# A change to a kernel

A Trainium2 kernel in raw Bass. Each change is traced through the code before it is run; then its result is given, and at the end why.

## The inputs

From the reference program:

~~~python
D_MODEL = 1024
BATCH = 1
SEQ = 512
DEPTH = 1
N_GROUPS = 4
GROUP_WIDTH = D_MODEL // N_GROUPS
HEAD_DIM = 64
GROUP_HEADS = GROUP_WIDTH // HEAD_DIM
CONV_CH = GROUP_WIDTH
CONV_WIDTH = 3
NSA_HEADS = GROUP_HEADS
CMP_LEN = 32
CMP_STRIDE = 16
SLC_LEN = 64
N_SLC = 16
WINDOW = 512
CMP_HIDDEN = GROUP_WIDTH
MLA_HEADS = GROUP_HEADS
Q_LORA = 3 * GROUP_WIDTH // 4
KV_LORA = GROUP_WIDTH // 2
NOPE_DIM = HEAD_DIM
ROPE_DIM = HEAD_DIM // 2
V_DIM = HEAD_DIM
ROPE_THETA = 10000.0
SB_HEADS = GROUP_HEADS
N_BUCKETS = 32
MAX_DISTANCE = 128
D_FF = 4 * D_MODEL
Q_BLOCK = 128
EPS = 1e-6
A_SIZES = [CONV_CH] * 3
NSA_SIZES = [NSA_HEADS * HEAD_DIM] + [HEAD_DIM] * 6 + [3 * NSA_HEADS]
MLA_SIZES = [Q_LORA, KV_LORA, ROPE_DIM]
SB_SIZES = [SB_HEADS * HEAD_DIM] * 3
IN_SIZES = A_SIZES + NSA_SIZES + MLA_SIZES + SB_SIZES
IN_COLS = sum(IN_SIZES)
f32 = jnp.float32
MEM_LEN = 256
HG_HEADS = 4
HG_KEY_DIM = 128
HG_VAL_DIM = 128
HG_KW = HG_HEADS * HG_KEY_DIM
HG_CHUNK = 64
def setup_inputs(seed=0):
    out = dict(first_inputs(seed))
    for name, value in second_inputs(seed + 1).items():
        if name != "x":
            out[name + "_2"] = value
    return out
def setup_inputs(seed=0):
    import zlib
    import numpy as np
    out = dict(_drawn_inputs(seed))
    spreads = {}
    factors = {'conv_b': 6.658,
     'nsa_q_norm': 8.0,
     'nsa_k_norm': 8.0,
     'mla_q_a_norm': 7.111,
     'mla_kv_norm': 5.164,
     'mla_q_norm': 7.855,
     'mla_k_norm': 7.165,
     'out_norm_w': 3.592,
     'norm2_w': 3.543,
     'norm_mix_2': 8.0,
     'lower_bounds_2': 8.0,
     'hg_norm_2': 8.0,
     'attn_sink_2': 8.0,
     'norm_mem_2': 8.0,
     'norm_mem_kv_2': 8.0,
     'norm_ffn_2': 20.468,
     'conv_b_2': 56.433,
     'final_norm_2': 8.039}
    for name, (base, spread) in spreads.items():
        noise = np.random.default_rng([zlib.crc32(name.encode()), seed]).standard_normal(out[name].shape)
        drawn = base * np.exp(spread * noise) if base else spread * noise
        out[name] = __import__('jax').numpy.asarray(drawn.astype(out[name].dtype))
    for name, factor in factors.items():
        out[name] = (out[name] * factor).astype(out[name].dtype)
    return out
~~~

## The kernel

This version passes the check below. Parts that the changes do not touch are left out, as marked.

~~~python
import math
from contextlib import ExitStack
import numpy as np
import concourse.bass as bass
from concourse import mybir
ALU = mybir.AluOpType
ACT = mybir.ActivationFunctionType
AX_X = mybir.AxisListType.X
F32 = mybir.dt.float32
F32R = mybir.dt.float32r
I32 = mybir.dt.int32
U32 = mybir.dt.uint32
P = 128
S = 512
D = 1024
TT = S // P
# ... lines 17 to 22 left out
PAIRS = 2
PART = 1024
N_CMP = 31
# ... lines 26 to 32 left out
def make_consts():
# ... lines 34 to 38 left out
    row, col = np.arange(P)[:, None], np.arange(P)[None, :]
# ... lines 40 to 75 left out
    at, where = 0, {}
# ... lines 77 to 93 left out
def two_blocks(nc, A, out):
    consts, where, _ = make_consts()
    ctx = ExitStack()
    with ctx:
# ... lines 98 to 101 left out
        SHARED = where["suffix"][0]
# ... lines 103 to 108 left out
        for names in (b1_names, b2_names):
            at = SHARED
# ... lines 111 to 120 left out
        col_at, at = {}, 0
# ... lines 122 to 124 left out
        def col(name, i=0, rows=slice(0, P)):
            return col_sb[rows, col_at[name] + i:col_at[name] + i + 1]
# ... lines 127 to 135 left out
        arena = sb("arena", 32 * S)
        strips = sb("strips", 4 * S)
        cmp_bias = sb("cmp_bias", 4 * S)
        sq = sb("sq", 4 * S)
# ... lines 140 to 144 left out
        prob = sb("prob", 2 * S)
        prob_t = sb("prob_t", 2 * S)
        small = sb("small", 64)
        def tile(buf, i, w=S):
            return buf[:, i * w:(i + 1) * w]
# ... lines 150 to 153 left out
        def ar(i, n=1):
            return arena[:, i * S:(i + n) * S]
        bank = [ctx.enter_context(nc.psum_tensor(f"bank{i}", [P, S], F32)) for i in range(8)]
        ident, ones, blk64 = const("ident"), const("ones"), const("blk64")
# ... lines 158 to 184 left out
        taken_dve = sem("taken_dve")
# ... lines 186 to 197 left out
        bias_out = sem("bias_out")
        bias_in = sem("bias_in")
        act_own = sem("act_own")
        dve_own = sem("dve_own")
# ... lines 202 to 205 left out
        blocks_out = sem("blocks_out")
# ... lines 207 to 228 left out
        def link(eng, who, ins):
            own[who][0] += 1
            ins.then_inc(own[who][1], 1)
            eng.wait_ge(own[who][1], own[who][0])
# ... lines 233 to 300 left out
        def part_list(i):
# ... lines 302 to 306 left out
            for cols, c0, src, *base in loads[i]:
                k, c = src.shape[1], src.shape[2]
                at = base[0] if base else 0
# ... lines 310 to 389 left out
        for kv in range(2):
# ... lines 391 to 471 left out
        for n, first in (("qr", 0), ("z", 2), ("v", 6), ("g", 8)):
            for h in range(8 if n == "z" else 4):
                split(f"{n}{h}", f"p{first + h // 2}", (h % 2) * P)
# ... lines 475 to 487 left out
        def taken(eng, name):
            n = tile_at[name]
            who = tiles[n][1]
            eng.wait_ge(taken_act if who == "act" else taken_dve, count(who, n + 1))
# ... lines 492 to 495 left out
        def filled(eng, name):
            eng.wait_ge(tile_filled, tile_at[name] + 1)
            return bank[bank_at[name]]
        def wait_released(eng, i):
            kind, value = released[i]
            eng.wait_ge({"tile": tile_filled, "split": w_split, "cmp": cmp_read}[kind], value)
# ... lines 502 to 510 left out
        def part(buf, name):
# ... lines 512 to 514 left out
            at = (pair_at[name] % PAIRS) * PART
            return buf[:, at:at + KT * cols].rearrange("p (k c) -> p k c", c=cols)
        next_part = {"act": 0, "pool": 0, "dve": w_part_at["wo0"]}
        def round_weights(eng, upto):
            while next_part["act"] <= w_part_at[upto]:
# ... lines 520 to 522 left out
                if name not in LAST_PARTS and pair_at[name] >= PAIRS:
# ... lines 524 to 526 left out
                    else:
                        filled(eng, last)
# ... lines 529 to 553 left out
                nc.gpsimd.tensor_tensor(part(w_low, name), raw_part(name), part(w_high, name).bitcast(F32),
                                        ALU.subtract).then_inc(w_split, 1)
                next_part["pool"] += 1
        AB, AV, AQ, KCVC, KSKW, KS2, KW2 = 0, 2, 4, 6, 7, 8, 9
# ... lines 558 to 568 stand in the diff
        blocks = ar(KCVC)
        misc = ar(MISC)
        hidden = misc[:, 0:128].rearrange("p (a n) -> p a n", n=32)
# ... lines 572 to 582 stand in the diff
            norms.append((src, lhs, rows, width, n, outs))
        lo, hi = slice(0, 64), slice(64, P)
        add_norm("cq", [ar(CQ), ar(CQ + 1)[lo]], [ones, ones[lo]], P, S, 192, [
            (ar(CQ), ar(CQ), col("qa"), (0, P)), (ar(CQ + 1)[lo], ar(CQ + 1)[lo], col("qa", 1, lo), (0, 64))])
# ... lines 587 to 600 stand in the diff
                if (t, h) == ("mq", 3):
                    add_out_norm(0)
# ... lines 603 to 610 stand in the diff
            add_norm(f"r{h}", [ar(h)], [ones], P, S, P, [(ar(h), ar(h), col("hgn", h), (0, P))])
        NORM_BANK = (4, 5)
        OUT_NORM_BANK = {"y1": 7, "y2": 7, "y3": 5}
        def norm_bank(name):
            return bank[OUT_NORM_BANK.get(name, NORM_BANK[norm_at[name] % 2])]
        def norm_squares(eng, name):
# ... lines 617 to 620 left out
            for i, a in enumerate(src):
                r0 = a.shape[0]
                last = nc.scalar.activation(sq[0:r0, (2 * (u % 2) + i) * S:(2 * (u % 2) + i) * S + w], a, ACT.Square)
            last.then_inc(nrm_sq, 1)
        def norm_sums(eng, name):
# ... lines 626 to 630 left out
            for i, a in enumerate(src):
                r0 = a.shape[0]
                at = (2 * (u % 2) + i) * S
                last = nc.tensor.matmul(norm_bank(name)[0:rows, 0:w], lhs[i], sq[0:r0, at:at + w],
# ... lines 635 to 654 left out
        def normed(eng, name):
            eng.wait_ge(nrm_out, norm_at[name] + 1)
        bigs, big_at, split_big_at = [], {}, {}
        def add_big(name, src, dst, gain, w=S):
# ... lines 659 to 673 left out
        def big_square(eng, name, k):
# ... lines 675 to 679 left out
            nc.scalar.activation(sq[:, (n % 2) * S:(n % 2) * S + w], src(k), ACT.Square).then_inc(big_sq, 1)
        def square_sum(eng, k):
            eng.wait_ge(big_sq, k + 1)
            nc.tensor.matmul(bank[BIG_BANK][:, :], ones, tile(sq, k % 2), start=k == 0, stop=k == 7).then_inc(big_add, 1)
# ... lines 684 to 687 left out
        def big_sum(eng, name):
            b = big_at[name]
            w = bigs[b][3]
            for k in range(8):
                n = 8 * b + k
                eng.wait_ge(big_sq, n + 1)
                s_k = sq[:, (n % 2) * S:(n % 2) * S + w]
# ... lines 695 to 731 left out
        def gained_high(eng, name, k, last_tile=None):
# ... lines 733 to 735 left out
            nc.scalar.activation(nt(k)[0], src(k), ACT.Copy, scale=col(gain, k)).then_inc(big_high, 1)
        def gained_low(eng, name, k):
# ... lines 738 to 740 left out
            nc.vector.scalar_tensor_tensor(low, src(k), col(gain, k), high.bitcast(F32), ALU.mult, ALU.subtract)\
                .then_inc(big_out, 1)
        LAST_TILES = ("wo7", "up31", "va", "mx7", "memo7", "u2_21")
        def nt_free(eng, name, k):
            if k == KT - 1:
                filled(eng, name)
# ... lines 747 to 751 left out
        def merge_at(m):
            return (ar(24), ar(25), ar(26), tile(prob, 0), tile(prob, 1), tile(prob_t, 0), tile(prob_t, 1),
                    tile(sq, 1))[m]
# ... lines 755 to 776 left out
        def round_hidden(eng, name, parts, n, before, up, ready=None, then=None):
# ... lines 778 to 792 left out
        units = []
        for hp in range(2):
            for h in (2 * hp, 2 * hp + 1):
                for qt in range(TT):
                    for kind in ("cmp", "slc", "win"):
                        units.append((kind, h, qt))
        N_NSA = len(units)
        for h in range(4):
            for qt in range(TT):
                units.append(("mla", h, qt))
        N_B1 = len(units)
        for h in range(8):
            for qt in range(TT):
                units.append(("gqa", h, qt))
        N_GQA = len(units)
        for h in range(4):
            for qt in range(TT):
                units.append(("mem", h, qt))
        N_ALL = len(units)
# ... lines 812 to 816 left out
        OUT_BANK = (5, 7)
        def score_bank(u):
            if units[u][0] == "mem":
                return bank[MEM_SCORE_BANK[u % 4]]
            return bank[(GQA_SCORE_BANK if units[u][0] == "gqa" else B1_SCORE_BANK)[u % 2]]
        def trans_bank(u):
            return bank[(GQA_TRANS_BANK if units[u][0] == "gqa" else TRANS_BANK)[u % 2]]
# ... lines 824 to 827 left out
        def key_tiles(u):
            kind, h, qt = units[u]
            if kind == "gqa":
                return list(range(max(0, qt - 1), min(TT - 1, qt + 1) + 1))
            if kind == "mem":
                return [0, 1]
            if kind == "cmp":
                return [0]
            return list(range(qt + 1))
        def width(u):
            return N_CMP if units[u][0] == "cmp" else P * len(key_tiles(u))
        def head_rows(h):
# ... lines 840 to 846 stand in the diff
                2 * h if kind == "mem" else h // 2)
        def scores(eng, u):
            kind, h, qt = units[u]
            if kind == "gqa":
                eng.wait_ge(score_sh, u - 1)
                if qt == 0 and h % 2 == 0:
                    eng.wait_ge(rope2, 2 + h // 2)
            elif kind == "mem":
                eng.wait_ge(exp_out, u - 3)
            elif u >= 2:
                eng.wait_ge(exp_out, u - 1)
# ... lines 858 to 869 stand in the diff
                k0 = key_tiles(u)[0] * P
                last = nc.tensor.matmul(b[:, 0:w], ar(QA + h // 2)[:, qs], ar(KA[2 * (h // 4) + h % 2])[:, k0:k0 + w],
                                        start=True, stop=True)
            else:
                for i in range(2):
                    last = nc.tensor.matmul(b[:, 0:w], ar(MEMQ + 2 * h + i)[:, qs], mem_k[:, 2 * h + i, :],
                                            start=i == 0, stop=i == 1)
# ... lines 877 to 884 stand in the diff
            b = score_bank(u)
            nm = nmax[:, u % 4:u % 4 + 1]
            eng.wait_ge(score_mm, u + 1)
            if u >= 4:
                eng.wait_ge(trans_mm, u - 3)
            if kind in ("cmp", "mem"):
# ... lines 891 to 893 left out
            if kind in ("slc", "win"):
                add = strips[:, h * S + (TT - 1 - qt) * P:(h + 1) * S]
            elif kind == "mla":
                add = const("causal")[:, (TT - 1 - qt) * P:S]
            else:
                k0 = (key_tiles(u)[0] - qt + 1) * P
                add = const("band")[:, k0:k0 + w]
            ins = nc.vector.tensor_tensor_reduce(prob_of(u), b[:, 0:w], add, -scale, NO_KEY, ALU.add, ALU.min, nm)
            if kind == "gqa":
# ... lines 903 to 905 left out
        def exps(eng, u):
            kind, h, qt = units[u]
            b = score_bank(u)
            nm, total = nmax[:, u % 4:u % 4 + 1], rsum[:, u % 4:u % 4 + 1]
            eng.wait_ge(score_sh, u + 1)
            if kind in ("cmp", "mem"):
                nc.scalar.activation(prob_of(u), b[:, 0:width(u)], ACT.Exp, bias=nm, scale=SCALE[kind],
                                     accum_out=total).then_inc(exp_out, 1)
                return
            if kind == "gqa":
                nc.scalar.activation(esink[:, u % 4:u % 4 + 1], sink_sb[:, h:h + 1], ACT.Exp, bias=nm)
            nc.scalar.activation(prob_of(u), prob_of(u), ACT.Exp, bias=nm, scale=-1.0,
                                 accum_out=total).then_inc(exp_out, 1)
        def normalise(eng, u):
            kind, h, qt = units[u]
            total, inv = rsum[:, u % 4:u % 4 + 1], rinv[:, u % 4:u % 4 + 1]
            eng.wait_ge(exp_out, u + 1)
            if kind == "cmp":
                link(eng, "dve", nc.vector.tensor_scalar(total, total, 1e-30, None, ALU.max))
            if kind == "gqa":
                link(eng, "dve", nc.vector.tensor_tensor(total, total, esink[:, u % 4:u % 4 + 1], ALU.add))
            link(eng, "dve", nc.vector.reciprocal(inv, total))
            if kind in ("cmp", "slc", "win"):
                g = 12 * qt + 3 * h + ("cmp", "slc", "win").index(kind)
                ins = nc.vector.tensor_scalar(prob_of(u), prob_of(u), inv, gates[:, g:g + 1], ALU.mult, ALU.mult)
            else:
                ins = nc.vector.tensor_scalar(prob_of(u), prob_of(u), inv, None, ALU.mult)
            ins.then_inc(prob_out, 1)
        def turn(eng, u):
            eng.wait_ge(prob_out, u + 1)
# ... lines 936 to 945 stand in the diff
        def copy_turned(eng, u):
# ... lines 947 to 955 stand in the diff
                nc.scalar.activation(dst, src, ACT.Copy).then_inc(trans_act, 1)
        def values(eng, u):
            kind, h, qt = units[u]
            copied(eng, u)
            g = out_group(u)
            if kind == "mem":
                if qt == 0:
                    eng.wait_ge(head_out, g)
                for m in range(2):
                    for i in range(2):
                        last = nc.tensor.matmul(
                            bank[OUT_BANK[m]][:, qt * P:(qt + 1) * P], mem_v[:, i, (2 * h + m) * P:(2 * h + m + 1) * P],
                            prob_t[:, (u % 2) * S + i * P:(u % 2) * S + (i + 1) * P], start=i == 0, stop=i == 1)
                last.then_inc(pv_mm, 1)
# ... lines 970 to 992 stand in the diff
            eng.wait_ge(pv_mm, u + 1)
            g = out_group(u)
            if units[u][0] == "mem":
                for m in range(2):
                    nc.scalar.activation(dst[m], bank[OUT_BANK[m]][:, :], ACT.Copy).then_inc(head_out, 1)
            else:
                nc.scalar.activation(dst, bank[OUT_BANK[g % 2]][:, :], ACT.Copy).then_inc(head_out, 1)
        def attend_pe(eng, u0, u1, ahead_by=3, between=None):
# ... lines 1001 to 1011 left out
        def attend_act(eng, u0, u1, pair_end, between=None):
# ... lines 1013 to 1025 left out
        def attend_dve_early(eng, u0, u1, between=None):
# ... lines 1027 to 1038 left out
        def attend_dve(eng, u0, u1, between=None):
# ... lines 1040 to 1051 left out
        def pair_end_b1(eng, u):
            kind, h, qt = units[u]
            if kind in ("win", "mla") and h % 2 == 1 and qt == TT - 1:
                take_heads(eng, u, yt(2 + h // 2 if kind == "win" else 4 + h // 2))
        ST_W = [S - kt * P for kt in range(TT)]
        ST_AT = [0, 512, 896, 1152]
        def stick(h, kt, which):
            at = (SZ * S) + (h % 2) * 2560 + which * 1280 + ST_AT[kt]
            return arena[:, at:at + ST_W[kt]]
        def stick_scores(eng, h, between=None):
            for kt in range(TT):
# ... lines 1063 to 1065 left out
                r = head_rows(h)
# ... lines 1067 to 1070 left out
        def stick_sums(eng, h, between):
            eng.wait_ge(sb_sp, 4 * h + 4)
            for kt in range(TT):
# ... lines 1074 to 1077 left out
                last = nc.tensor.matmul(b[:, 0:ST_W[kt]], const("suffix"), stick(h, kt, 1), start=True,
                                        stop=kt == TT - 1)
                for later in range(kt + 1, TT):
                    last = nc.tensor.matmul(b[:, (later - kt) * P:ST_W[kt]], ones, stick(h, later, 1), start=False,
                                            stop=later == TT - 1)
                last.then_inc(sb_c, 1)
                between(eng, kt)
        def stick_values(eng, h):
            for kt in range(TT):
                eng.wait_ge(sb_e, 4 * h + kt + 1)
                last = nc.tensor.matmul(bank[OUT_BANK[h // 2]][head_rows(h), kt * P:S],
                                        sv[:, kt, 64 * h:64 * h + 64], stick(h, kt, 0),
                                        start=kt == 0, stop=kt == TT - 1)
            last.then_inc(sb_o, 1)
        def stick_logs(eng, h):
            for kt in range(TT):
# ... lines 1094 to 1122 left out
        def take_stick(eng, hp):
            eng.wait_ge(sb_o, 2 * hp + 2)
            nc.scalar.activation(yt(6 + hp), bank[OUT_BANK[hp]][:, :], ACT.Copy).then_inc(head_out, 1)
        QH, FG, VR, GR, QA = 0, 4, 12, 16, 20
# ... lines 1127 to 1129 left out
        va_flat = ar(29, 3)[:, 0:5 * 64 * TT]
# ... lines 1131 to 1176 left out
        G_KEY = (ar(27), tile(cmp_bias, 3))
        G_SUM = (ar(28), acc[:, :])
        G_X = (ar(29), ar(30), tile(sq, 0), tile(sq, 2))
        N_X = len(G_X)
# ... lines 1181 to 1187 left out
        LEVELS = 7
# ... lines 1189 to 1234 left out
        def rec_end_mul(eng, g):
            eng.wait_ge(end_exp, g + 1)
            q, h = G_QUERY[g % 2], g // 2
            at = P - 1 if g % 2 == 0 else 0
# ... lines 1239 to 1306 left out
        def level_scores(eng, g, i):
            at = 8 * g + i
# ... lines 1309 to 1312 left out
            if at >= 2:
                eng.wait_ge(level_out, at - 1)
            for c in range(TT):
                cs = slice(c * P, (c + 1) * P)
                keys, qs = (G_X[(LEVELS * g + i - 1) % N_X],) * 2 if i else (G_KEY[g % 2], ar(QH + g // 2))
                last = nc.tensor.matmul(bank[at % 2][:, cs], keys[:, cs], qs[:, cs], start=True, stop=True)
            last.then_inc(level_mm, 1)
        def level_keep(eng, g, i):
            at = 8 * g + i
            eng.wait_ge(level_mm, at + 1)
            dst = G_SCORE[g % 2].rearrange("p (c t) -> p c t", t=P)
            src = bank[at % 2][:, :].rearrange("p (c t) -> p c t", t=P)
            if i == 0:
                if g >= 2:
                    eng.wait_ge(rec_mm, g // 2)
                ins = nc.vector.tensor_tensor(dst, src, ident.unsqueeze(1).to_broadcast([P, TT, P]), ALU.mult)
            else:
                eng.wait_ge(level_out, at)
                mask = const(f"lv{'fb'[g % 2]}{i - 1}").bitcast(U32).unsqueeze(1).to_broadcast([P, TT, P])
                ins = nc.vector.copy_predicated(dst, mask, src)
            ins.then_inc(level_out, 1)
        def rec_values(eng, h):
# ... lines 1335 to 1338 left out
            for c in range(TT):
                cs = slice(c * P, (c + 1) * P)
                terms = [(ar(VR + c)[:, h * P:(h + 1) * P], G_SCORE[d][:, cs]) for d in range(2)]
                for d in range(2):
                    i = c - 1 if d == 0 else TT - 2 - c
# ... lines 1344 to 1365 left out
        def mem_raw_pair(i):
            return ar((CQ, CQ + 1, CKV, KSKW)[i])
        def mem_raw(k):
            return mem_raw_pair(k // 2)[:, 256 * (k % 2):256 * (k % 2 + 1)]
        def mem_square(k):
            return ar(SQT, 4)[:, 256 * k:256 * (k + 1)]
        x_tok = ar(16, 8).rearrange("p (t d) -> p t d", d=D)
# ... lines 1373 to 1380 stand in the diff
            r = col_at[name] + i
            n, w = src.shape
            column_loads.append((row_stage[r % P:r % P + n, r // P, c0:c0 + w], src))
        def vector(name, v, i=0, c0=0):
# ... lines 1385 to 1391 left out
        for c0 in (0, 64):
            vector("qn", A["nsa_q_norm"][0], 0, c0)
            vector("kn0", A["nsa_k_norm"][0, 0], 0, c0)
            vector("kn12", A["nsa_k_norm"][0, 1 + c0 // 64], 0, c0)
        for kv in range(2):
            rows_of("pos", A["cmp_pos"][0, kv].rearrange("(j a) d -> j (a d)", a=2), 16 * kv)
# ... lines 1398 to 1439 left out
                    for dst, src in column_loads:
                        eng.dma_start(dst, src).then_inc(cols_in, 16)
                fetch(i)
            eng.wait_ge(out_done, 16 * 4)
# ... lines 1444 to 1450 stand in the diff
            eng.dma_start(const_sb[:, SHARED:SHARED + b1_cols],
                          A["consts"][:, SHARED:SHARED + b1_cols]).then_inc(const1_in, 16)
            for h in range(4):
                taken(eng, f"fwd{h}1")
                if h:
                    eng.wait_ge(bias_out, 32 * h)
                eng.dma_start(strip_dram[h].rearrange("(p y) -> p y", y=STRIP), stage_strip).then_inc(bias_out, 16)
                eng.dma_start(fwd_dram[h].rearrange("(p y) -> p y", y=FWD), stage_fwd).then_inc(bias_out, 16)
                split_weights(eng, ("kcvc", "n_q0", "n_q1", "a_c0")[h])
            eng.wait_ge(bias_out, 128)
            for h in range(4):
                eng.dma_start(
                    strips[:, h * S:(h + 1) * S],
# ... lines 1464 to 1470 stand in the diff
            for k in range(8):
                eng.wait_ge(mem_sq, k // 2 + 1)
                a = acc[:, 0:256]
# ... lines 1474 to 1496 left out
            nc.gpsimd.memset(small[:, 62:63], 0.0).then_inc(gqa_zero, 1)
# ... lines 1498 to 1515 left out
        def _(eng):
            eng.wait_ge(const_in, 16)
            def turn_input(k):
                eng.wait_ge(x_in[k // 4], 16)
                b = open_tile(eng, f"x{k}")
                for t in range(TT):
                    last = nc.tensor.transpose(b[:, t * P:(t + 1) * P], x_tok[:, t, k * P:(k + 1) * P], ident)
# ... lines 1523 to 1528 left out
            nc.tensor.transpose(bank[7][0:P, 0:KT], row_stage[0:KT, 0, :], ident[0:KT, 0:KT]).then_inc(cols_turned, 1)
# ... lines 1530 to 1557 left out
            def turn_tokens(eng, name, from_tile, src):
                taken(eng, from_tile)
                b = open_tile(eng, name)
                for t in range(TT):
                    last = nc.tensor.transpose(b[:, t * P:(t + 1) * P], src[:, t * P:(t + 1) * P], ident)
# ... lines 1563 to 1641 left out
            def features_and_compress(name, kv, half):
                if half == 0:
                    open_tile(eng, f"hid{kv}")
                    eng.wait_ge(blocks_out, kv + 1)
# ... lines 1646 to 1725 left out
            b = open_tile(eng, "kc")
# ... lines 1727 to 1736 left out
            b = open_tile(eng, "vc")
# ... lines 1738 to 1747 left out
            def mem_pair(eng, u):
# ... lines 1749 to 1758 left out
                for k in (k0, k0 + 1):
                    if is_key:
                        at = k * 256 + (u // 4 % 2) * P
# ... lines 1762 to 1836 left out
            def att_branch(m, k):
# ... lines 1838 to 1840 left out
                at = 256 * k + (m % 2) * P
# ... lines 1842 to 1862 left out
            for m in range(8):
# ... lines 1864 to 1867 left out
                for k in range(4):
                    at = 512 * k + (m % 4) * P
# ... lines 1870 to 1899 left out
        def _(eng):
            nc.scalar.preload_act_table_set("natural_log_exp_and_others")
            def take(name, dst, rows=P, w=S, func=ACT.Copy, scale=1.0, bias=0.0):
                b = filled(eng, name)
                nc.scalar.activation(dst, b[0:rows, 0:w], func, scale=scale, bias=bias).then_inc(taken_act, 1)
# ... lines 1905 to 2124 left out
            def pair_end_gqa(eng, u):
                _, h, qt = units[u]
# ... lines 2127 to 2171 left out
            def pair_end_mem(eng, u):
                _, h, qt = units[u]
# ... lines 2174 to 2204 left out
        def _(eng):
# ... lines 2206 to 2209 left out
            def take(name, dst, rows=P, w=S):
                b = filled(eng, name)
                nc.vector.tensor_copy(dst, b[0:rows, 0:w]).then_inc(taken_dve, 1)
            for k in range(4):
                take(f"x{k}", xt(k))
# ... lines 2215 to 2219 left out
            for k in range(4, 8):
                take(f"x{k}", xt(k))
# ... lines 2222 to 2231 left out
            def take_normed(name, dst, rows=P):
                b = filled(eng, name)
                nc.vector.tensor_tensor(dst, b[0:rows, :], in_rb[0:rows, :], ALU.mult).then_inc(taken_dve, 1)
            def take_query(name, dst):
                b = filled(eng, name)
                nc.vector.scalar_tensor_tensor(dst, b[:, :], 0.125, in_rb[:, :], ALU.mult, ALU.mult).then_inc(taken_dve, 1)
            def take_raw_pairs():
                b = filled(eng, "kcvc")
# ... lines 2240 to 2242 left out
                last.then_inc(taken_dve, 1)
            def take_bias(h, kind):
                if h:
                    eng.wait_ge(bias_out, 32 * h)
                dst, rows, w = {"strip": (stage_strip, P, STRIP // 2), "fwd": (stage_fwd, N_CMP, FWD // 2)}[kind]
                for i in range(2):
                    take(f"{kind}{h}{i}", dst[:, i * w:(i + 1) * w], rows, w)
            def rope(r, src, dsts, rows):
                eng.wait_ge(turned, r + 1)
                t1, t2 = rope_scratch[rows, 0:S], rope_scratch[rows, S:2 * S]
# ... lines 2253 to 2259 left out
            def gated_conv(i):
                b = filled(eng, f"a_u{i}")
                taken(eng, f"a_c{i}")
                v, y = ar(AB + i), tile(sq, 1 + 2 * i)
                nc.vector.tensor_tensor(v, v, b[:, :], ALU.mult).then_inc(taken_dve, 1)
                taken(eng, f"a_u{i}")
                link(eng, "dve", nc.vector.tensor_tensor(v, v, in_rb[:, :], ALU.mult))
                link(eng, "dve", nc.vector.tensor_scalar(y, v, col("conv_w", 4 + i), col("conv_b", i),
                                                         ALU.mult, ALU.add))
                link(eng, "dve", nc.vector.scalar_tensor_tensor(y[:, 1:S], v[:, 0:S - 1], col("conv_w", 2 + i),
                                                                y[:, 1:S], ALU.mult, ALU.add))
                link(eng, "dve", nc.vector.scalar_tensor_tensor(y[:, 2:S], v[:, 0:S - 2], col("conv_w", i),
                                                                y[:, 2:S], ALU.mult, ALU.add))
                nc.vector.tensor_tensor(y, y, in_rb[:, :], ALU.mult).then_inc(conv_v, 1)
            def conv_gate(i):
                b = filled(eng, f"a_b{i}")
                eng.wait_ge(conv_v, 2)
                nc.vector.tensor_tensor(yt(i), tile(sq, 1 + 2 * i), b[:, :], ALU.mult).then_inc(taken_dve, 1)
            def blocks_of(kv):
                src = (kcd, vcd)[kv].rearrange("p (n l) -> p l n", l=16)
                dst = (blocks, ar(AV + 1))[kv][:, 0:16 * N_CMP].rearrange("p (j n) -> p j n", n=N_CMP)
                pos = col_sb[:, col_at["pos"] + 16 * kv:col_at["pos"] + 16 * kv + 16].unsqueeze(2)
                for half in range(2):
                    js = slice(8 * half, 8 * half + 8)
                    last = nc.vector.tensor_tensor(dst[:, js, :], src[:, 0:16:2, half:half + N_CMP],
                                                   pos[:, js, :].to_broadcast([P, 8, N_CMP]), ALU.add)
                last.then_inc(blocks_out, 1)
            def hidden_silu(kv):
                b = filled(eng, f"hid{kv}")
                eng.wait_ge(hid_exp, kv + 1)
                e = hid_e[:, :, 0:N_CMP]
                link(eng, "dve", nc.vector.tensor_scalar(e, e, 1.0, None, ALU.add))
                link(eng, "dve", nc.vector.reciprocal(e, e))
                nc.vector.tensor_tensor(hidden[:, 2 * kv:2 * kv + 2, 0:N_CMP],
                                        b[:, 0:64].rearrange("p (a n) -> p a n", n=32)[:, :, 0:N_CMP], e,
                                        ALU.mult).then_inc(taken_dve, 1)
                taken(eng, f"hid{kv}")
                nc.vector.tensor_copy(small[:, 60:61], e[:, 0, 0:1]).then_inc(hid_out, 1)
# ... lines 2298 to 2308 left out
            nc.vector.reciprocal(gates, gates).then_inc(gates_out, 1)
            norm_apply(eng, "cq")
            take_normed("nv", ar(MK))
            take_bias(1, "fwd")
# ... lines 2313 to 2322 stand in the diff
            take_bias(3, "strip")
# ... lines 2324 to 2335 stand in the diff
            query_rope(1)
            norm_apply(eng, "mk0")
            query_rope(2)
            norm_apply(eng, "mk1")
# ... lines 2340 to 2350 left out
            take_query("s_q1", ar(SQT + 1))
            norm_apply(eng, "mq2")
            take_normed("s_k0", ar(SKT))
            hidden_silu(1)
# ... lines 2355 to 2362 stand in the diff
                    take_normed(f"s_v{u // 4 - 1}", sv_raw[u // 4 - 1])
                if u - 1 in STICK_TURN_AT:
                    i = STICK_TURN_AT.index(u - 1)
                    b = filled(eng, f"svt{i}")
                    nc.vector.tensor_copy(sv[:, :, i * P:(i + 1) * P], b[:, :].rearrange("p (t c) -> p t c", c=P))\
                        .then_inc(taken_dve, 1)
                if u not in range(8, 12):
                    return
                for k in (2 * u - 16, 2 * u - 15):
                    nc.vector.scalar_tensor_tensor(mem_t(k), mem_raw(k), col("nmkv", k), mem_rb, ALU.mult, ALU.mult)\
# ... lines 2373 to 2375 left out
            for h in range(4):
# ... lines 2377 to 2379 left out
                take(f"memv{h}", mem_v1[h])
# ... lines 2381 to 2393 left out
            def add_to_residual(name, k):
                b = filled(eng, name)
                nc.vector.tensor_tensor(xt(k), xt(k), b[:, :], ALU.add).then_inc(taken_dve, 1)
# ... lines 2397 to 2445 left out
            def relu_of(m):
                b = filled(eng, f"up{m}")
# ... lines 2448 to 2450 left out
                dve.scalar_tensor_tensor(ar(m), b[:, :], 0.0, rb[:, 0:S], ALU.max, ALU.mult).then_inc(taken_dve, 1)
# ... lines 2452 to 2479 left out
            for i in range(5):
                name, dst = (f"qa{i}", ar(QA + i)) if i < 4 else ("ka", ar(K_RAW))
                b = filled(eng, name)
                nc.vector.tensor_tensor(dst, b[:, :], rb[:, 0:S], ALU.mult).then_inc(taken_dve, 1)
# ... lines 2484 to 2492 left out
            def silu_of(h, name, dst, exp_done):
# ... lines 2494 to 2496 left out
                dve.scalar_tensor_tensor(q, b[:, :], P ** -0.5 if name == "qr" else 1.0, q, ALU.mult, ALU.mult)\
                    .then_inc(taken_dve, 1)
            b = filled(eng, "va")
            nc.vector.tensor_tensor(tile(strips, 2), b[:, :], rb[:, 0:S], ALU.mult).then_inc(taken_dve, 1)
            eng.wait_ge(trig_act, 2)
            split_on_dve(eng, w_part_at["qr1"])
            def rope_of(i):
# ... lines 2504 to 2511 left out
                lo, hi = slice(0, 64), slice(64, P)
# ... lines 2513 to 2517 left out
            for i in range(4):
                rope_of(i)
                silu_of(i, "qr", QH, qr_exp)
                if i == 0:
                    b = filled(eng, "vat")
                    nc.vector.tensor_copy(va[:, :, 1:4:2, :], b[:, :].rearrange("p (t a c) -> p t a c", a=2, c=64))\
                        .then_inc(taken_dve, 1)
                split_on_dve(eng, w_part_at["qr2"] + i)
            def rest_of_tile(eng, u):
# ... lines 2527 to 2535 left out
                elif name:
# ... lines 2537 to 2539 left out
                    dve.tensor_copy(dst, b[:, :].rearrange("p (t d) -> p t d", d=P)).then_inc(taken_dve, 1)
# ... lines 2541 to 2544 left out
            def att_gate(m):
                b = filled(eng, f"att{m}")
                eng.wait_ge(gate_sig, 2 * m + 1)
                dve.tensor_tensor(merge_at(m), b[:, :], merge_at(m), ALU.mult).then_inc(taken_dve, 1)
# ... lines 2549 to 2575 left out
            for m in range(8):
                b = filled(eng, f"rec{m}")
                eng.wait_ge(gate_sig, 16)
                dve.tensor_tensor(gate_at(m), b[:, :], gate_at(m), ALU.mult).then_inc(taken_dve, 1)
# ... lines 2580 to 2585 left out
            for m in range(8):
                b = filled(eng, f"memq{m}")
                eng.wait_ge(big_rb, big_at["mem"] + 1)
                dve.tensor_tensor(ar(MEMQ + m), b[:, :], rb[:, 0:S], ALU.mult).then_inc(taken_dve, 1)
                low_ahead(eng, f"memq{m}")
            def rests_of_head(eng, u):
                _, h, qt = units[u]
# ... lines 2593 to 2603 left out
            def conv2(m):
# ... lines 2605 to 2609 left out
                dve.tensor_tensor(g[:, 1:S + 1], b[:, :], rb[:, 0:S], ALU.mult).then_inc(taken_dve, 1)
# ... lines 2611 to 2615 left out
            for i in range(11):
# ... lines 2617 to 2619 left out
                for m in (2 * i, 2 * i + 1):
# ... lines 2621 to 2627 left out
                    dve.tensor_tensor(ar(m), x, b[:, :], ALU.mult).then_inc(taken_dve, 1)
# ... lines 2629 to 2658 left out
~~~

## The check

Each version is built for the chip and then run in the instruction-level simulator with its race detector on. The run must end, and the outputs must be finite and agree with the reference within bounds. A version can fail by a data race, a semaphore race, a deadlock, NaN or inf, wrong values, a read of memory that it has not written, or a refusal by the build. The simulator fills memory that was never written with NaN and refuses most reads of bytes that still belong to an earlier tile.

## Change 1, to the kernel above

~~~diff
--- before.py
+++ after.py
@@ -558,11 +558,14 @@
         SZ = 10
         CQ, MQ, MK = 10, 12, 16
         SQT, SKT, CKV = 20, 22, 24
-        NV, SV, MV = 25, 26, 28
+        NV, SV = 25, 2
         KCD, MISC = 30, 31
-        nv = ar(NV)
+        nv_raw = ar(KCD)
+        nv_flat = arena[:, NV * S:NV * S + 5 * 64 * TT]
+        nv = nv_flat.rearrange("p (t a c) -> p t a c", a=5, c=64)
+        mv_flat = arena[:, NV * S + 5 * 64 * TT:NV * S + 11 * 64 * TT]
+        mv = mv_flat.rearrange("p (n a c) -> p n a c", a=3, c=64)
         sv = ar(SV, 2).rearrange("p (t c) -> p t c", c=256)
-        mv = ar(MV, 2).rearrange("p (t c) -> p t c", c=256)
         gates = small[:, 0:48]
         kcd = ar(KCD)
         vcd = ar(AV)
@@ -572,11 +575,13 @@
         hid_e = misc[:, 128:192].rearrange("p (a n) -> p a n", n=32)
         kc_raw = misc[:, 192:224]
         kc = misc[:, 224:256]
-        vc = misc[:, 256:320]
+        vc = misc[:, 320:512]
         yt = (ar(AB), ar(AB + 1), ar(AQ), ar(AQ + 1), ar(KS2), ar(KW2), ar(SQT), ar(SQT + 1)).__getitem__
-        nmax = misc[:, 320:324]
-        rsum = misc[:, 324:328]
-        rinv = misc[:, 328:332]
+        nmax = misc[:, 256:260]
+        rsum = misc[:, 260:264]
+        rinv = misc[:, 264:268]
+        def query(h):
+            return tile(cmp_bias, h)
         norms, norm_at = [], {}
         def add_norm(name, src, lhs, rows, width, n, outs):
             norm_at[name] = len(norms)
@@ -587,14 +592,14 @@
         add_norm("ckv", [ar(CKV)], [ones], P, S, P, [(ar(CKV), ar(CKV), col("kvn"), (0, P))])
         add_norm("kskw", [ar(KSKW)], [blk64], P, S, 64, [
             (ar(KS2)[lo], ar(KSKW)[lo], col("kn12", 0, lo), (0, 64)),
-            (ar(KS2)[hi], ar(KSKW)[lo], col("kn12", 0, lo), (0, 64)),
-            (ar(KW2)[lo], ar(KSKW)[hi], col("kn12", 0, hi), (64, P)),
-            (ar(KW2)[hi], ar(KSKW)[hi], col("kn12", 0, hi), (64, P))])
+            (ar(KW2)[lo], ar(KSKW)[hi], col("kn12", 0, hi), (64, P))])
         def add_out_norm(g):
             add_norm(f"y{g}", [yt(2 * g), yt(2 * g + 1)], [ones, ones], P, S, 256,
                      [(yt(2 * g + i), yt(2 * g + i), col("onw", 2 * g + i), (0, P)) for i in range(2)])
         for i in range(2):
-            add_norm(f"q{i}", [ar(AQ + i)], [blk64], P, S, 64, [(ar(AQ + i), ar(AQ + i), col("qn"), (0, P))])
+            add_norm(f"q{i}", [ar(AQ + i)], [blk64], P, S, 64, [
+                (query(2 * i)[lo], ar(AQ + i)[lo], col("qn", 0, lo), (0, 64)),
+                (query(2 * i + 1)[lo], ar(AQ + i)[hi], col("qn", 0, hi), (64, P))])
         r96 = slice(0, 96)
         for t, base, gain in (("mk", MK, "mkn"), ("mq", MQ, "mqn")):
             for h in range(4):
@@ -603,8 +608,7 @@
                 add_norm(f"{t}{h}", [ar(base + h)[r96]], [ones[r96, r96]], 96, S, 96,
                          [(ar(base + h)[r96], ar(base + h)[r96], col(gain, 0, r96), (0, 96))])
         add_norm("kc", [kc_raw[lo, 0:N_CMP]], [ones[lo, 0:64]], 64, N_CMP, 64, [
-            (kc[lo, 0:N_CMP], kc_raw[lo, 0:N_CMP], col("kn0", 0, lo), (0, 64)),
-            (kc[hi, 0:N_CMP], kc_raw[lo, 0:N_CMP], col("kn0", 0, lo), (0, 64))])
+            (kc[lo, 0:N_CMP], kc_raw[lo, 0:N_CMP], col("kn0", 0, lo), (0, 64))])
         for g in range(1, 4):
             add_out_norm(g)
         for h in range(4):
@@ -840,7 +844,7 @@
             return slice(64 * (h % 2), 64 * (h % 2) + 64)
         def pv_last(u):
             kind, h, qt = units[u]
-            return h % 2 == 1 and qt == TT - 1 if kind == "gqa" else kind not in ("cmp", "slc")
+            return kind not in ("cmp", "slc") and h % 2 == 1 and qt == TT - 1
         def out_group(u):
             kind, h, qt = units[u]
             return {"cmp": 0, "slc": 0, "win": 0, "mla": 2, "gqa": 6, "mem": 10}[kind] + (
@@ -858,12 +862,8 @@
             b = score_bank(u)
             w, qs = width(u), slice(qt * P, (qt + 1) * P)
             if kind in ("cmp", "slc", "win"):
-                r = head_rows(h)
-                keys = {"cmp": kc, "slc": ar(KS2), "win": ar(KW2)}[kind][r, 0:w]
-                last = nc.tensor.matmul(b[:, 0:w], ar(AQ + h // 2)[r, qs], keys, start=True, stop=kind != "cmp")
-                if kind == "cmp":
-                    last = nc.tensor.matmul(b[:, 0:w], cmp_bias[0:N_CMP, h * S + qt * P:h * S + (qt + 1) * P],
-                                            ident[0:N_CMP, 0:N_CMP], start=False, stop=True)
+                keys = {"cmp": kc, "slc": ar(KS2), "win": ar(KW2)}[kind][:, 0:w]
+                last = nc.tensor.matmul(b[:, 0:w], query(h)[:, qs], keys, start=True, stop=True)
             elif kind == "mla":
                 last = nc.tensor.matmul(b[:, 0:w], ar(MQ + h)[0:96, qs], ar(MK + h)[0:96, 0:w], start=True, stop=True)
             elif kind == "gqa":
@@ -877,8 +877,10 @@
             last.then_inc(score_mm, 1)
         SCALE = {"cmp": 64 ** -0.5, "slc": 64 ** -0.5, "win": 64 ** -0.5, "mla": 96 ** -0.5, "gqa": 64 ** -0.5,
                  "mem": 256 ** -0.5}
+        def prob_buffer(u):
+            return (tile(prob, 0), tile(prob, 1), tile(sq, 2), tile(sq, 3))[u % 4]
         def prob_of(u):
-            return (tile(prob, 0), tile(prob, 1), tile(sq, 2), tile(sq, 3))[u % 4][:, 0:width(u)]
+            return prob_buffer(u)[:, 0:width(u)]
         def shift(eng, u):
             kind, h, qt = units[u]
             scale, w = SCALE[kind], width(u)
@@ -936,10 +938,9 @@
             if u >= 2:
                 copied(eng, u - 2)
             b = trans_bank(u)
-            p = prob_of(u)
+            p = prob_buffer(u)
             for i in range(len(key_tiles(u))):
-                w = min(P, width(u))
-                last = nc.tensor.transpose(b[0:w, i * P:(i + 1) * P], p[:, i * P:i * P + w], ident)
+                last = nc.tensor.transpose(b[:, i * P:(i + 1) * P], p[:, i * P:(i + 1) * P], ident)
             last.then_inc(trans_mm, 1)
         def copied(eng, u):
             eng.wait_ge(trans_dve if u % 2 else trans_act, u // 2 + 1)
@@ -947,9 +948,8 @@
             eng.wait_ge(trans_mm, u + 1)
             if u >= 2:
                 eng.wait_ge(pv_mm, u - 1)
-            r = N_CMP if units[u][0] == "cmp" else P
             w = P * len(key_tiles(u))
-            dst, src = prob_t[0:r, (u % 2) * S:(u % 2) * S + w], trans_bank(u)[0:r, 0:w]
+            dst, src = prob_t[:, (u % 2) * S:(u % 2) * S + w], trans_bank(u)[:, 0:w]
             if u % 2:
                 nc.vector.tensor_copy(dst, src).then_inc(trans_dve, 1)
             else:
@@ -970,23 +970,20 @@
                 return
             if qt == 0 and h % 2 == 0 and kind in ("cmp", "mla", "gqa") and g >= 2:
                 eng.wait_ge(head_out, g - 1)
-            o = bank[OUT_BANK[g % 2]][head_rows(h), qt * P:(qt + 1) * P]
-            if kind == "gqa":
-                o = bank[OUT_BANK[g % 2]][:, qt * P:(qt + 1) * P]
+            o = bank[OUT_BANK[g % 2]][:, qt * P:(qt + 1) * P]
+            odd = h % 2
+            first = qt == 0 and not odd and kind not in ("slc", "win")
             n = len(key_tiles(u))
             for i, kt in enumerate(key_tiles(u)):
-                r = N_CMP if kind == "cmp" else P
                 if kind == "cmp":
-                    v = vc[0:N_CMP, 0:64]
+                    v, at = vc, 64 * (1 - odd)
                 elif kind in ("slc", "win"):
-                    v = nv[:, kt * P + (64 if kind == "win" else 0):kt * P + (64 if kind == "win" else 0) + 64]
+                    v, at = nv_flat, 320 * kt + (P if kind == "win" else 0) + 64 * (1 - odd)
                 elif kind == "mla":
-                    v = mv[:, kt, 64 * h:64 * h + 64]
+                    v, at = mv_flat, 192 * (2 * kt + h // 2) + 64 * odd
                 else:
-                    at = 320 * kt + P * (h // 4) + 64 * (1 - h % 2)
-                    v = va_flat[:, at:at + P]
-                first = qt == 0 and h % 2 == 0 if kind == "gqa" else kind not in ("slc", "win")
-                last = nc.tensor.matmul(o, v, prob_t[0:r, (u % 2) * S + i * P:(u % 2) * S + (i + 1) * P],
+                    v, at = va_flat, 320 * kt + P * (h // 4) + 64 * (1 - odd)
+                last = nc.tensor.matmul(o, v[:, at:at + P], prob_t[:, (u % 2) * S + i * P:(u % 2) * S + (i + 1) * P],
                                         start=i == 0 and first, stop=i == n - 1 and pv_last(u))
             last.then_inc(pv_mm, 1)
         def take_heads(eng, u, dst):
@@ -1373,8 +1370,8 @@
         hot_sb = ar(26, 4)[0:33, 0:STRIP + FWD]
         rel_rep = ar(31)[0:33].rearrange("b (h p) -> b h p", p=P)
         stage_strip, stage_fwd = prob_t[:, 0:STRIP], prob[0:N_CMP, 0:FWD]
-        rope_scratch = ar(SV, 2)
-        sv_raw = ar(AV), ar(KCD)
+        rope_scratch = prob
+        sv_raw = ar(KCVC), tile(sq, 0)
         row_stage = ar(24)[:, 0:2 * P].rearrange("r (g p) -> r g p", p=P)
         column_loads = []
         def rows_of(name, src, i=0, c0=0):
@@ -1444,7 +1441,10 @@
         @block.gpsimd
         def _(eng):
             eng.dma_start(const_sb[:, 0:SHARED], A["consts"][:, 0:SHARED]).then_inc(const_in, 16)
-            nc.gpsimd.memset(small[:, 60:62], 0.0)
+            link(eng, "pool", nc.gpsimd.memset(small[:, 60:62], 0.0))
+            link(eng, "pool", nc.gpsimd.memset(ar(KS2, 2)[64:P], 0.0))
+            link(eng, "pool", nc.gpsimd.memset(prob[64:P, :], 0.0))
+            link(eng, "pool", nc.gpsimd.memset(cmp_bias[64:P, :], 0.0))
             eng.wait_ge(x_in[1], 16)
             eng.dma_start(hot_sb, A["hot"]).then_inc(hot_in, 16)
             split_weights(eng, "ckv")
@@ -1464,7 +1464,7 @@
                     strip_dram[h, P - 1:P - 1 + P * (STRIP - 1)].rearrange("(p y) -> p y", y=STRIP - 1)[:, 0:S],
                 ).then_inc(bias_in, 16)
                 eng.dma_start(
-                    cmp_bias[0:N_CMP, h * S:(h + 1) * S],
+                    query(h)[64:64 + N_CMP],
                     fwd_dram[h, 480:480 + N_CMP * (FWD - 16)].rearrange("(p y) -> p y", y=FWD - 16)[:, 0:S],
                 ).then_inc(bias_in, 16)
             split_weights(eng, "a_u1")
@@ -2313,10 +2313,11 @@
             norm_apply(eng, "ckv")
             take_raw_pairs()
             take_bias(2, "strip")
-            take("nvt", nv)
             taken(eng, "kcvc")
-            for kv in range(2):
-                blocks_of(kv)
+            blocks_of(0)
+            eng.wait_ge(blocks_out, 1)
+            take("nvt", nv_raw)
+            blocks_of(1)
             take_normed("kskw", ar(KSKW))
             take_bias(2, "fwd")
             take_normed("n_q0", ar(AQ))
@@ -2324,12 +2325,21 @@
             norm_apply(eng, "kskw")
             take_normed("n_q1", ar(AQ + 1))
             take_bias(3, "fwd")
+            nc.vector.memset(nv[:, :, 0:5:2, :], 0.0)
+            nc.vector.memset(mv[:, :, 1, :], 0.0)
+            nc.vector.memset(vc, 0.0)
+            nc.vector.tensor_copy(kc[64:P, 0:N_CMP], ident[64:P, 64:64 + N_CMP])
+            taken(eng, "nvt")
+            link(eng, "dve", nc.vector.tensor_copy(nv[:, :, 1:4:2, :], nv_raw.rearrange("p (t a c) -> p t a c", a=2, c=64)))
             eng.wait_ge(const1_in, 16)
             rope(0, ar(CQ + 1), [ar(MK + h) for h in range(4)], slice(64, 96))
             norm_apply(eng, "q0")
             take_normed("a_c0", ar(AB))
             for i in range(2):
-                take(f"mv{i}", ar(MV + i))
+                b = filled(eng, f"mv{i}")
+                nc.vector.tensor_copy(mv[:, 4 * i:4 * i + 4, 0:3:2, :], b[:, :].rearrange("p (n a c) -> p n a c", a=2, c=64))\
+                    .then_inc(taken_dve, 1)
+            eng.wait_ge(bias_out, 128)
             query_rope(0)
             norm_apply(eng, "q1")
             take_normed("a_c1", ar(AB + 1))
@@ -2355,8 +2365,11 @@
             norm_apply(eng, "y0")
             norm_apply(eng, "mq3")
             norm_apply(eng, "kc")
+            normed(eng, "kc")
+            for u in range(4):
+                nc.vector.memset(prob_buffer(u)[:, N_CMP:P], 0.0)
             take_normed("s_k1", ar(SKT + 1))
-            take("vc", vc[0:N_CMP], N_CMP, 64)
+            take("vc", vc[0:N_CMP, 64:P], N_CMP, 64)
             eng.wait_ge(mem_factor, 1)
             def normalise_memory(eng, u):
                 if u in (4, 8):
~~~

### Trace

1. The diff in order.
   - Constants: `NV, SV = 25, 2`. `MV` goes. `nv_raw = ar(KCD)`, `nv_flat` starts at `NV * S`, and `mv_flat` starts at `NV * S + 5 * 64 * TT`.
   - `misc`: `vc` moves to 320:512, and `nmax`, `rsum`, `rinv` move to 256:268. `query(h)` is `tile(cmp_bias, h)`.
   - Norms: `kskw` and `kc` lose their high-half outputs, and `q0`, `q1` write `query`.
   - `pv_last` covers more kinds.
   - `scores`: full-partition operands and no bias matmul.
   - `prob_buffer`, `turn`, `copy_turned`: full 128 columns and rows.
   - `values`: a 128-wide stationary operand into whole rows of `bank[OUT_BANK[g % 2]]`.
   - Scratch: `rope_scratch = prob`, and `sv_raw` becomes `ar(KCVC), tile(sq, 0)`.
   - Pool: three linked memsets of rows 64:P. The bias DMA goes to `query(h)[64:95]`.
   - DVE: `nvt` goes to `nv_raw`, followed by memsets, the identity copy into `kc`, the spread into `nv`, strided `mv` copies, a wait on `bias_out`, memsets of `prob` columns, and `vc` at 64:P.

2. Arena spans, with S = 512 and TT = 4. `nv_flat` is 25*512 = 12800 up to 12800 + 1280 = 14080. `mv_flat` is 14080 up to 12800 + 11*256 = 15616. `ar(KCD)` = `ar(30)` is 15360 up to 15872, and `ar(31)` starts at 15872. `mv` therefore stays clear of `misc` but covers columns 0:256 of `ar(30)`, which are also `nv_raw` and `kcd`. The lifetimes decide whether this is harmless.

3. `mv` as `p (n a c)` with a = 3, c = 64 has n = 1536/192 = 8. Block n starts at 14080 + 192n.
   - n = 0: the middle slot is 14144:14208, inside `ar(27)`.
   - n = 6: the block is 15232:15424 and its middle slot 15296:15360, ending exactly where `ar(30)` begins.
   - n = 7: the block is 15424:15616 and its middle slot 15488:15552, which is `ar(30)` columns 128:192.

4. Does anything live occupy those columns when `nc.vector.memset(mv[:, :, 1, :], 0.0)` runs? The DVE order is `blocks_of(0)`, `eng.wait_ge(blocks_out, 1)`, `take("nvt", nv_raw)`, `blocks_of(1)`, `kskw`, `n_q0`, `n_q1`, `take_bias(3, "fwd")`, the memset of `nv`, the memset of `mv`, the memset of `vc`, the copy into `kc`, `taken(eng, "nvt")`, then the linked `tensor_copy(nv[:, :, 1:4:2, :], nv_raw.rearrange("p (t a c) -> p t a c", a=2, c=64))`. The raw values are already in `ar(30)` when the memset comes, and their only printed reader comes after it. Columns 128:192 are t = 1, a = 0, so the selected-branch values of token tile 1 are overwritten with zero.

5. Does a semaphore order that memset before the copy that reads the same columns? The `mv` memset has no `then_inc` and no `link`. The following `vc` memset and `kc` copy have none either. `taken(eng, "nvt")` waits on the count of the earlier PSUM take, issued before the memset, so it can be met while the memset is still in flight. The Trainium skill's VectorE page says the DRAIN does not make a same-engine read-after-write safe, and that such a read needs a semaphore or its equivalent. It reports that one intervening DVE operation removed the stale read in its measurement, and two intervene here. That is a hardware observation about timing, not a semaphore edge. This kernel itself puts `link` between dependent DVE instructions, as in `gated_conv`. To the race detector, the memset's write and the copy's read of 15488:15552 are unordered.

6. The later `mv` takes also touch `ar(30)`: `mv1` fills n = 4 to 7, including 15424:15488 and 15552:15616. The `nv` spread is wrapped in `link`, so its reads have finished by then. That place closes.

7. `kcd` is read by `blocks_of(0)`, and `wait_ge(blocks_out, 1)` stands before `take("nvt", nv_raw)`. `blocks_of(1)` reads `ar(AV)` and not `ar(30)`. Reusing `ar(30)` for the raw values is ordered.

8. The score algebra. Rows 64:P of `ar(KS2, 2)` become zero, which cancels the bias rows of `query` for slc and win. For cmp, `kc[64:P, 0:31]` receives `ident[64:P, 64:95]`, an identity in its first 31 rows. Rows 95:127 of `kc` there are zero. The bias DMA fills `query(h)` rows 64:95, and rows 95:127 stay zero from the Pool memset. The product adds the bias once, as the removed second matmul did. Stale NaN in rows 64:P is excluded because every one is written.

9. Value slices. For slc with h even, at = 320*kt + 64: slots 1 and 2, value then zero. With h odd, at = 320*kt: slots 0 and 1, zero then value. For win, at = 320*kt + 192 or + 128 gives slots 3,4 or 2,3. The `nv` memset covers slots 0, 2 and 4. For mla, at = 192*(2*kt + h//2) + 64*odd gives value, zero or zero, value. For cmp, `vc` has width 192, its value sits at 64:128, and at is 64 or 0. All agree with `head_rows`.

10. The accumulation group: unit h = 0, qt = 0 of cmp starts `bank[OUT_BANK[g % 2]]`. The first-matmul bit clearing covers the whole bank, so later columns overwrite and then accumulate. The odd head adds zero onto the other half. `pv_last` is true only for h odd, qt = 3 of win, mla or gqa, matching the `take_heads` points.

11. The padding of cmp probabilities: `prob_buffer(u)[:, N_CMP:P]` is zeroed for all four buffers. Slc and win units later overwrite buffers, and u % 4 for cmp units runs 0, 3, 2, 1 at u = 0, 3, 6, 9. By u = 6, buffer 2 holds the win unit 2 in columns 0:128, so columns 31:128 hold stale finite probabilities. They turn into rows 31:128 of `prob_t`, and `vc` is zero in rows 31:127, so the product is zero. That closes.

12. `rope_scratch = prob`: rope 0 uses rows 64:96 while `stage_fwd` is rows 0:31. `wait_ge(bias_out, 128)` stands before `query_rope(0)`, so staging reads are over. `sv_raw[1] = tile(sq, 0)` depends on omitted squares and is left undecided.

13. Weighing. The earliest fault is at the `nv` spread: an unsignalled DVE memset of `mv` block 7 writes bytes the copy reads, with no wait between that covers the memset, on every schedule. Even with program order honoured, 64 columns of the selected values would be zero, which would give wrong numbers. The race report should come before the output comparison. The forecast is a data race, with wrong values as the alternative.

Verdict before the run: it fails with a data race (chance of passing: 4 in 100).

### Result

The version failed with a data race.

~~~text
RaceCondition: Single-core race (core 0)
READ(arena) without proper synchronization with prior op WRITE(arena) which is DVE instruction #67, but this READ is only synchronized with DVE instructions through #60.
Prior Instruction I-11944 : DVE Memset out=[dt.float32@arena_set+14144:[[16384, 128], [192, 8], [1, 64]]] mode=Const constant=0 
Current Instruction I-11948 : DVE TensorCopy wait:S[taken_dve]>=24 out=[dt.float32@arena_set+12864:[[16384, 128], [320, 4], [128, 2], [1, 64]]] in=[dt.float32@arena_set+15360:[[16384, 128], [1, 512]]]  update:S[dve_own]++1
~~~

## Trying a fix

Steps 4 and 5 found it: memset #67 at 14080 + 64 clears 15488:15552 in block 7, inside the copy's input at 15360, ordered only through #60. The zeroing must follow the linked copy; a link placed before the copy would still destroy raw values.

~~~diff
--- before.py
+++ after.py
@@ -2327,9 +2327,9 @@
             take_bias(3, "fwd")
             nc.vector.memset(nv[:, :, 0:5:2, :], 0.0)
-            nc.vector.memset(mv[:, :, 1, :], 0.0)
             nc.vector.memset(vc, 0.0)
             nc.vector.tensor_copy(kc[64:P, 0:N_CMP], ident[64:P, 64:64 + N_CMP])
             taken(eng, "nvt")
             link(eng, "dve", nc.vector.tensor_copy(nv[:, :, 1:4:2, :], nv_raw.rearrange("p (t a c) -> p t a c", a=2, c=64)))
+            nc.vector.memset(mv[:, :, 1, :], 0.0)
             eng.wait_ge(const1_in, 16)
             rope(0, ar(CQ + 1), [ar(MK + h) for h in range(4)], slice(64, 96))
~~~

The link after the spread makes DVE wait until nv_raw has been read, so the later memset can neither race with that read nor clear its source. The two mv takes write slots 0 and 2, disjoint from slot 1, and their later increments cover the memset for other engines. No count or space changes. The main risk is a second fault hidden so far, around the prob_buffer memsets or the reuse of tile(sq, 0), whose neighbouring lines are partly left out. Chance of passing: 66 in 100.

The patched version passed the check.

The pass confirms that the reordered lines meet the check; the patched version was not run on a chip. The patch cures the fault: `link` completes the last read of `nv_raw` before the zeroing starts. It adds no wait and keeps the whole change. The doubt about the `prob_buffer` memsets and `tile(sq, 0)`, which rests partly on left-out lines, raised no report in this run.

## Why change 1 failed

The deciding rule is on the Trainium skill's VectorE page: the DRAIN after a DVE instruction does not make a same-engine read after a write safe. The race detector found no semaphore wait between the memset and the copy that covers the memset. Here the memset must also come after the copy, because it destroys the copy's source.

Before the change, `take("nvt", nv)` wrote straight into `ar(25)`, `mv` lay in `ar(28, 2)`, and no padding was zeroed, so neither a staging copy nor an overlap existed.

On a chip, program order alone zeroes `nv_raw` columns 128:192, the selected-branch values of token tile 1, so wrong values follow from the code (not run). The page's measurement that one intervening DVE op removed the stale read does not help, because the fresh bytes are the wrong ones.

The trace in hindsight. Steps 3 to 5 decided it, and they hold: the overlap 15488:15552, the order of the instructions, and a wait that covers only the earlier take.

Two side claims are wrong. Step 1 says that `pv_last` "covers more kinds"; it can be true for the same kinds as before, and the limit to odd h and qt = 3, which held only for gqa, now applies to all of them. Step 10 says `pv_last` is "true only for h odd, qt = 3 of win, mla or gqa"; the printed expression is also true for mem at odd h and qt = 3. The mem case has no effect, since mem returns before `values` uses it.

The second consequence named in step 13, zeroed selected values, has the same cause and is absent from the patched version, where the memset follows the copy. The doubt about `sv_raw` and `tile(sq, 0)` in step 12 rested on left-out lines; the simulator pass of the patched version shows no fault there, and settles nothing about a chip.

To carry over. When a change packs zero-padded blocks over a raw staging buffer, compute the address span of every strided memset down to its last block, and check that each overlapping write of the packed blocks is ordered after the last read of the raw data, as the wait in `link` does here.
